# A change to a kernel

A Trainium2 kernel in Tile. Each change is traced through the code before it is run; then its result is given, and at the end why.

## The inputs

From the reference program:

~~~python
D_MODEL = 1024
BATCH = 1
SEQ = 1024
DEPTH = 1
CHUNK = 64
LEFT_CHUNKS = 8
BAND = (LEFT_CHUNKS + 1) * CHUNK
Q_BLOCK = 128
MLA_HEADS = 8
MLA_Q_RANK = 256
MLA_KV_RANK = 128
MLA_NOPE = 64
MLA_ROPE = 32
MLA_QK = MLA_NOPE + MLA_ROPE
MLA_V = 64
ROPE_THETA = 10000.0
CA_HEADS = 8
CA_HEAD_DIM = 64
REL_CLIP = 128
D_MIX = MLA_HEADS * MLA_V + CA_HEADS * CA_HEAD_DIM
D_IN = MLA_Q_RANK + MLA_KV_RANK + MLA_ROPE + 3 * CA_HEADS * CA_HEAD_DIM
D_FF = 2816
CONV_WIDTH = 3
N_MOD = 6
EPS = 1e-6
NEG_INF = -1e30
kernel_name = "hybrid_mla_chunkband_convffn_adaln"
_drawn_inputs = setup_inputs
def setup_inputs(seed: int = 0) -> dict:
    key = jax.random.key(seed)
    ks = jax.random.split(key, 24)
    f32 = jnp.float32
    def nrm(k, shape, fan_in):
        return jax.random.normal(k, shape, f32) * (fan_in ** -0.5)
    def gain(k, shape):
        return 1.0 + 0.05 * jax.random.normal(k, shape, f32)
    L = DEPTH
    x = jax.random.normal(ks[0], (BATCH, SEQ, D_MODEL), f32)
    c = jax.random.normal(ks[1], (BATCH, D_MODEL), f32)
    offsets = jax.random.randint(ks[2], (BATCH, 1), 0, 4096, dtype=jnp.int32)
    positions = (offsets + jnp.arange(SEQ, dtype=jnp.int32)[None, :]).astype(jnp.int32)
    return {
        "x": x,
        "c": c,
        "positions": positions,
        "w_ada": nrm(ks[3], (L, D_MODEL, N_MOD * D_MODEL), D_MODEL),
        "b_ada": 0.02 * jax.random.normal(ks[4], (L, N_MOD * D_MODEL), f32),
        "g_attn_norm": gain(ks[5], (L, D_MODEL)),
        "w_in": nrm(ks[6], (L, D_MODEL, D_IN), D_MODEL),
        "g_q_latent": gain(ks[7], (L, MLA_Q_RANK)),
        "g_kv_latent": gain(ks[8], (L, MLA_KV_RANK)),
        "w_q_up": nrm(ks[9], (L, MLA_Q_RANK, MLA_HEADS * MLA_QK), MLA_Q_RANK),
        "w_kv_up": nrm(ks[10], (L, MLA_KV_RANK, MLA_HEADS * (MLA_NOPE + MLA_V)), MLA_KV_RANK),
        "g_mla_q": gain(ks[11], (L, MLA_QK)),
        "g_mla_k": gain(ks[12], (L, MLA_QK)),
        "g_ca_q": gain(ks[13], (L, CA_HEAD_DIM)),
        "g_ca_k": gain(ks[14], (L, CA_HEAD_DIM)),
        "rel_bias": 0.5 * jax.random.normal(ks[15], (L, CA_HEADS, 2 * REL_CLIP + 1), f32),
        "w_out": nrm(ks[16], (L, D_MIX, D_MODEL), D_MIX),
        "g_mlp_norm": gain(ks[17], (L, D_MODEL)),
        "w_up": nrm(ks[18], (L, D_MODEL, 2 * D_FF), D_MODEL),
        "conv_w": nrm(ks[19], (L, CONV_WIDTH, 2 * D_FF), CONV_WIDTH),
        "conv_b": 0.02 * jax.random.normal(ks[20], (L, 2 * D_FF), f32),
        "w_down": nrm(ks[21], (L, D_FF, D_MODEL), D_FF),
    }
def setup_inputs(seed=0):
    import zlib
    import numpy as np
    out = dict(_drawn_inputs(seed))
    spreads = {}
    factors = {'g_attn_norm': 8.0,
     'g_q_latent': 8.0,
     'g_kv_latent': 5.771,
     'g_mla_q': 8.0,
     'g_mla_k': 8.0,
     'g_ca_q': 8.0,
     'g_ca_k': 8.0,
     'conv_b': 18.254,
     'g_mlp_norm': 6.295}
    for name, (base, spread) in spreads.items():
        noise = np.random.default_rng([zlib.crc32(name.encode()), seed]).standard_normal(out[name].shape)
        drawn = base * np.exp(spread * noise) if base else spread * noise
        out[name] = __import__('jax').numpy.asarray(drawn.astype(out[name].dtype))
    for name, factor in factors.items():
        out[name] = (out[name] * factor).astype(out[name].dtype)
    return out
~~~

## The kernel

This version passes the check below. Parts that the changes do not touch are left out, as marked.

~~~python
import math
from contextlib import ExitStack
import numpy as np
import concourse.bacc as bacc
import concourse.bass as bass
import concourse.tile as tile
from concourse import mybir
from concourse.bass_utils import run_bass_kernel_spmd
from concourse.masks import make_identity
F32 = mybir.dt.float32
F32R = mybir.dt.float32r
F16 = mybir.dt.float16
# ... lines 13 to 16 left out
AX = mybir.AxisListType
PSUM = bass.MemoryType.PSUM
MUL, ADD, SUB, MIN, MAX = ALU.mult, ALU.add, ALU.subtract, ALU.min, ALU.max
P = 128
D = 1024
S = 1024
NT = S // P
ND = D // P
# ... lines 25 to 27 left out
BIG = 1e30
QR, KVR, ROPE, NOPE, VD = 256, 128, 32, 64, 64
QK = NOPE + ROPE
HD = 64
# ... lines 32 to 44 stand in the diff
C_RB = 159
C_CV = 167
NC_PACK = C_CV + 44 * 4
TWO_PI = 2.0 * math.pi
# ... lines 49 to 51 left out
def layer_kernel(ctx, tc, I, out):
    nc = tc.nc
    pe, act, dve, pool, sp = nc.tensor, nc.scalar, nc.vector, nc.gpsimd, nc.sync
    def f32(ap):
        return ap.bitcast(F32)
    def scale_pool(o, i, s):
        pool.tensor_scalar(o, i, s, 1.0, op0=MUL, op1=MUL)
    def hi_of(eng, o, i):
        if eng == "a":
            act.activation(o, i, AF.Copy)
        elif eng == "p":
            pool.tensor_scalar(o, i, 1.0, 0.0, op0=MUL, op1=ADD)
        else:
            dve.tensor_copy(o, i)
    def lo_of(eng, o, i, hi):
        (pool if eng == "p" else dve).tensor_tensor(o, i, f32(hi), op=SUB)
    cst = ctx.enter_context(tc.tile_pool(name="cst", bufs=1))
    dram = ctx.enter_context(tc.tile_pool(name="dram", bufs=1, space=bass.MemoryType.DRAM))
    oT_d = dram.tile([ND, P, S], F32, name="oT_d")
    part_d = dram.tile([NT, P, D], F32, name="part_d")
    ga_d = dram.tile([P, D], F32, name="ga_d")
    x1_d = dram.tile([NT, P, D], F32, name="x1_d")
    g_d = dram.tile([NF, P, S], F32, name="g_d")
    pk = cst.tile([P, NC_PACK], F32, name="pk")
    sp.dma_start(pk[:], I["pack"])
    pos_i = cst.tile([P, NT], I32, name="pos_i")
    sp.dma_start(pos_i[:], I["pos"])
    ident = cst.tile([P, P], F32, name="ident")
    make_identity(nc, ident)
    ones = cst.tile([P, P], F32, name="ones")
# ... lines 82 to 87 stand in the diff
    gk_ca = cst.tile([P, 1], F32, name="gk_ca")
    dve.scalar_tensor_tensor(gk_ca[:], pk[:, C_CAQ:C_CAQ + 1], -(HD ** -0.5),
                             pk[:, C_CAK:C_CAK + 1], op0=MUL, op1=MUL)
    gk_m = cst.tile([P, 1], F32, name="gk_m")
    dve.scalar_tensor_tensor(gk_m[:QK], pk[:QK, C_MQ:C_MQ + 1], -(QK ** -0.5),
                             pk[:QK, C_MK:C_MK + 1], op0=MUL, op1=MUL)
    dve.memset(gk_m[NOPE:QK], -(QK ** -0.5))
    def rsqrt_mean(r, ss, n, cols=None):
        sc = ss if cols is None else ss[:, cols]
        pool.tensor_scalar(sc, sc, 1.0 / n, EPS, op0=MUL, op1=ADD)
        pool.tensor_tensor(r, ss, nhalf[:].to_broadcast(list(r.shape)), op=ALU.pow)
    right = tc.tile_pool(name="hw", bufs=1, side="right")
    hw = right.__enter__()
    att_pg = tc.tile_pool(name="apg", bufs=1, side="left")
    apg = att_pg.__enter__()
# ... lines 103 to 106 left out
    psA = tc.tile_pool(name="psA", bufs=1, space=PSUM)
    ps = psA.__enter__()
    startp = tc.tile_pool(name="start", bufs=1, side="left")
    st = startp.__enter__()
    def rtile(name, shape=(P, 512), dt=F32):
        return apg.tile(list(shape), dt, name=name, tag="R", bufs=4)
    def qtile(name):
        return apg.tile([P, 512], F32, name=name, tag="sq", bufs=2)
    def atile(name):
        return apg.tile([P, 256], F32, name=name, tag="A", bufs=3)
    def pgtile(shape, dt, name):
        return apg.tile(shape, dt, name=name, tag="pg", bufs=6)
    def gemm3(pt, pairs, start=True, stop=True):
        n = len(pairs)
        for i, (sh, sl, mh, ml) in enumerate(pairs):
            pe.matmul(pt, sh, mh, start=(start and i == 0), stop=False)
            pe.matmul(pt, sh, ml, start=False, stop=False)
            pe.matmul(pt, sl, mh, start=False, stop=(stop and i == n - 1))
    trail = []
    def gemm3_f(pt, pairs, step=GSTEP):
# ... lines 127 to 135 left out
    def load_w(name, src, ncol, he="a", ssw=None):
        tiles = []
        for k in range(ND):
            if ncol <= 256:
                w = hw.tile([P, 2, 256], F32R, name=f"{name}s{k}", tag="ws", bufs=16)
                hi, lo = w[:, 0, :ncol], w[:, 1, :ncol]
            else:
                wh = hw.tile([P, 512], F32R, name=f"{name}h{k}", tag="ws", bufs=16)
                wl = hw.tile([P, 512], F32R, name=f"{name}l{k}", tag="ws", bufs=16)
                hi, lo = wh[:, :ncol], wl[:, :ncol]
# ... lines 146 to 170 left out
    csb = st.tile([P, D], F32, name="csb")
    sp.dma_start(csb[:], I["c_rep"])
    act.activation(csb[:], csb[:], AF.Silu)
    bsc = st.tile([P, ND], F32, name="bsc")
    dve.tensor_scalar(bsc[:], pk[:, C_B + 8:C_B + 16], 1.0, None, op0=ADD)
    load_ada(0)
    for t in range(NT):
        xt = xs[t]
        junk = st.tile([P, D], mybir.dt.bfloat16, name=f"xj{t}", tag="hv", bufs=2)
        act.activation(junk[:], xt[:], AF.Square, accum_out=ssx[:, t:t + 1])
# ... lines 181 to 187 stand in the diff
            return buf[cnt[0] // 4 % 6][:, cnt[0] % 4]
        def rnd(src, q):
            o = T()
            dve.tensor_scalar(o, src, q, MAGIC, op0=MUL, op1=ADD)
            dve.tensor_scalar(o, o, MAGIC, None, op0=SUB)
            return o
        def fma(n, c, b):
            o = T()
            dve.scalar_tensor_tensor(o, n, c, b, op0=MUL, op1=ADD)
            return o
        p1 = _grid(TWO_PI, 2.0 ** -9)
# ... lines 199 to 212 left out
        nm = rnd(rem, 2.0 ** -8)
        lo = fma(nm, -(2.0 ** 8), rem)
        tot = reduce(lo)
        for n, w in ((nh, 2.0 ** 20), (nm, 2.0 ** 8)):
            c = w - round(w / TWO_PI) * TWO_PI
            c1 = _grid(c, 2.0 ** -9)
# ... lines 219 to 232 left out
        for tab, c0 in ((tabq, C_RQ), (tabk, C_RK)):
# ... lines 234 to 240 left out
    def mod_transpose(src, k, h, row, pspool, psum_tag, pb, hpool, tag, tmp, nbuf, heng, leng):
        pt = pspool.tile([P, 512], F32, name=f"ht_ps{row}_{k}_{h}", tag=psum_tag, bufs=pb)
        for j in range(4):
            pe.transpose(pt[:, j * P:(j + 1) * P], src(j), ident[:])
        pg = hpool.tile([P, 2, 512], F32R, name=f"hT{row}_{k}_{h}", tag=tag, bufs=nbuf)
        a, b = modT[:, row, k:k + 1], modT[:, row + 1, k:k + 1]
        v = tmp.tile([P, 512], F32, name=f"hv{row}_{k}_{h}", tag="hv", bufs=2)
        if heng == "a":
            act.activation(pg[:, 0], pt[:], AF.Identity, scale=a, bias=b)
        act.activation(v[:], pt[:], AF.Identity, scale=a, bias=b)
        if heng != "a":
            hi_of(heng, pg[:, 0], v[:])
        lo_of(leng, pg[:, 1], v[:], pg[:, 0])
# ... lines 254 to 260 stand in the diff
        tmp = cst.tile([P, 1], F32, name=f"adat{d}", tag="adat", bufs=2)
        for i, (init, o) in enumerate(((bsc[:, d:d + 1], tmp[:]), (pk[:, C_B + d:C_B + d + 1], modT[:, 1, d:d + 1]))):
            w = wada[2 * d + i]
            dve.tensor_tensor_reduce(w[:], w[:], csb[:], 1.0, init, MUL, ADD, accum_out=o)
        dve.tensor_tensor(modT[:, 0, d:d + 1], tmp[:], pk[:, C_GA + d:C_GA + d + 1], op=MUL)
        for h in range(2):
            hT[d, h] = mod_transpose(lambda j: xs[4 * h + j][:, d * P:(d + 1) * P], d, h, 0, ps, ("T", "pv")[h], 1,
                                     hw, "hT", st, 16, "ap"[h], "pv"[h])
# ... lines 269 to 277 stand in the diff
    def pow2_scale(nm, ssw, b2, n, fac):
        t = cst.tile([P, 3, ND], F32, name=f"vs{nm}")
        dve.tensor_tensor(t[:, 0, :n], ssw, b2, op=MUL)
        pt = ps.tile([P, 512], F32, name=f"vsp{nm}", tag="mm", bufs=2)
        pe.matmul(pt[:, :n], ones[:], t[:, 0, :n], start=True, stop=True)
        dve.tensor_reduce(t[:, 1, 0:1], pt[:, :n], axis=AX.X, op=ADD)
        dve.tensor_scalar(t[:, 1, 0:1], t[:, 1, 0:1], fac, 1e-30, op0=MUL, op1=ADD)
        pool.tensor_tensor(t[:, 1, 1:2], t[:, 1, 0:1], nhalf[:], op=ALU.pow)
        ab = cst.tile([P, 2], F32, name=f"vab{nm}")
        dve.tensor_scalar(t[:, 2, 0:1].bitcast(I32), t[:, 1, 1:2].bitcast(I32), 0x7F800000, None, op0=ALU.bitwise_and)
        dve.reciprocal(t[:, 2, 1:2], t[:, 2, 0:1])
# ... lines 289 to 295 stand in the diff
    hb2 = cst.tile([P, ND], F32, name="hb2")
    dve.tensor_tensor(hb2[:], modT[:, 0, :], modT[:, 0, :], op=MUL)
    dve.scalar_tensor_tensor(hb[:], hb[:], 1.0 / D, hb2[:], op0=MUL, op1=ADD)
    gb2 = cst.tile([P, 1], F32, name="gb2")
    dve.tensor_tensor(gb2[:], pk[:, C_GKL:C_GKL + 1], pk[:, C_GKL:C_GKL + 1], op=MUL)
    def qk_norm(src_psum, nm, qn, j0):
        raw = rtile(f"raw{nm}")
        act.activation(raw[:], src_psum, AF.Copy)
        sq = qtile(f"sq{nm}")
        act.activation(sq[:], raw[:], AF.Square)
        ss = cst.tile([P, 8], F32, name=f"ss{nm}", tag="ss", bufs=4)
        r = cst.tile([P, 8], F32, name=f"r{nm}", tag="rr", bufs=4)
        dve.tensor_reduce(ss[:], sq[:].rearrange("p (a b) -> p a b", a=8), axis=AX.X, op=ADD)
        rsqrt_mean(r[:], ss[:], HD)
        pool.tensor_tensor(qn[:, j0:j0 + 2, :].rearrange("p t (a b) -> p (t a) b", a=4),
                           raw[:].rearrange("p (a b) -> p a b", a=8),
                           r[:].unsqueeze(2).to_broadcast([P, 8, HD]), op=MUL)
    def proj2(pt, t0, w, ncol):
        for i in range(2):
            h, j = divmod(t0 + i, 4)
            sl = slice(j * P, (j + 1) * P)
            yield from gemm3_f(pt[:, i * ncol:(i + 1) * ncol],
                               [(hT[k, h][:, 0, sl], hT[k, h][:, 1, sl]) + w[k] for k in range(ND)])
    qns, vts = {}, {}
    def f_qk(p):
        w = load_w(f"wq{p}_", I["w_qk"][p], 256)
        for h in range(2):
            qns[p, h] = pgtile([P, 4, 256], F32, f"qn{p}_{h}")
        for t in range(0, NT, 2):
# ... lines 325 to 330 stand in the diff
        for t in range(0, NT, 2):
# ... lines 332 to 352 stand in the diff
                acc = atile(f"aacc{m}_{n}")
                c0 = m * D + n * 256
                for k in range(ND):
                    w = atile(f"aw{m}_{n}_{k}")
                    sp.dma_start(w[:], I["w_ada"][k * P:(k + 1) * P, c0:c0 + 256])
                    if k == 0:
                        dve.tensor_scalar(acc[:], w[:], cs[:, 0:1], None, op0=MUL)
                    else:
                        dve.scalar_tensor_tensor(acc[:], w[:], cs[:, k:k + 1], acc[:], op0=MUL, op1=ADD)
# ... lines 362 to 365 left out
                pt = ps.tile([P, 512], F32, name=f"p_ada{m}_{n}", tag="mm", bufs=2)
# ... lines 367 to 380 left out
    def gate_bcast(pt, acc, c0, w, alloc):
        br = alloc(f"brow{c0}")
# ... lines 383 to 395 left out
    def f_m():
        w = load_w("wm_", I["w_m"], NM)
        lat = {}
        for t in range(NT):
            h, j = divmod(t, 4)
            sl = slice(j * P, (j + 1) * P)
            pt = ps.tile([P, 512], F32, name=f"mp_{t}", tag="mm", bufs=2)
# ... lines 403 to 407 left out
            r = cst.tile([P, 2], F32, name=f"mr_{t}", tag="rr", bufs=4)
            act.activation(sq[:, :QR], raw[:, :QR], AF.Square, accum_out=ss[:, 0:1])
            act.activation(sq[:, QR:QR + KVR], raw[:, QR:QR + KVR], AF.Square, accum_out=ss[:, 1:2])
            act.activation(sq[:, QR + KVR:NM], raw[:, QR + KVR:NM], AF.Square, accum_out=ssr[:, t:t + 1])
            pool.tensor_scalar(ss[:, 0:1], ss[:, 0:1], 1.0 / QR, EPS, op0=MUL, op1=ADD)
            rsqrt_mean(r[:], ss[:], KVR, cols=slice(1, 2))
            pool.tensor_scalar(raw[:, :QR], raw[:, :QR], r[:, 0:1], 1.0, op0=MUL, op1=MUL)
            pool.tensor_scalar(raw[:, QR:QR + KVR], raw[:, QR:QR + KVR], r[:, 1:2], 1.0, op0=MUL, op1=MUL)
            rope_apply(kr[:, t:t + 1, :], raw[:, QR + KVR:NM].unsqueeze(1), tabk, t, 1, raw[:, NM:NM + 64])
# ... lines 417 to 423 stand in the diff
                    gain = pk[:, C_GQL + b:C_GQL + b + 1]
                    act.activation(pg[:, 0], ptt[:], AF.Copy, scale=gain)
                    dve.scalar_tensor_tensor(pg[:, 1], ptt[:], gain, f32(pg[:, 0]), op0=MUL, op1=SUB)
                    latT[b, h] = pg
                    yield 436
    G = {}
    def g4(shape, dt, name):
        return G["4"].tile(shape, dt, name=name, tag="G4", bufs=8)
    def g3(shape, dt, name):
        return G["3"].tile(shape, dt, name=name, tag="G3", bufs=16)
    mq, mk, mv = {}, {}, {}
    def f_up(gr):
        if gr == 0:
            right.__exit__(None, None, None)
            for i in "4v3":
                G["cm" + i] = tc.tile_pool(name="gp" + i, bufs=1, side="right", reuse_waits="tile")
# ... lines 440 to 448 left out
        raw = qtile(f"wkr{gr}")
# ... lines 450 to 452 left out
        act.activation(junk[:, 0:256].rearrange("p (a b) -> p a b", a=4),
                       raw[:].rearrange("p (a b) -> p a b", a=4)[:, :, NOPE:], AF.Square, accum_out=ssw[:])
        vscale["m", gr] = pow2_scale(f"m{gr}", ssw[:], gb2[:], 1, float(KVR))
        sc = vscale["m", gr][0]
        wk = g4([P, 2, 512], F32R, f"wk{gr}")
        hi_of("a", wk[:, 0], raw[:])
        lo_of("p", wk[:, 1], raw[:], wk[:, 0])
        for t in range(NT):
            h, j = divmod(t, 4)
            sl = slice(j * P, (j + 1) * P)
# ... lines 463 to 469 stand in the diff
            raw = rtile(f"uqr{gr}_{t}")
            act.activation(raw[:, :384], pt[:, :384], AF.Copy)
            sq = qtile(f"usq{gr}_{t}")
            act.activation(sq[:, :384], raw[:, :384], AF.Square)
            ss = cst.tile([P, 4], F32, name=f"uss{gr}_{t}", tag="ss", bufs=4)
            r = cst.tile([P, 4], F32, name=f"ur{gr}_{t}", tag="rr", bufs=4)
            dve.tensor_reduce(ss[:], sq[:, :384].rearrange("p (a b) -> p a b", a=4), axis=AX.X, op=ADD)
            rsqrt_mean(r[:], ss[:], QK)
            q_t = mq[gr, t // 2][:, t % 2]
            dve.tensor_tensor(q_t, raw[:, :384].rearrange("p (a b) -> p a b", a=4),
                              r[:].unsqueeze(2).to_broadcast([P, 4, QK]), op=MUL)
            rope_apply(q_t[:, :, NOPE:], q_t[:, :, NOPE:], tabq, t, 4, raw[:, 0:256])
            pt = ps.tile([P, 512], F32, name=f"ku{gr}_{t}", tag="mm", bufs=2)
            yield from gemm3_f(pt[:], [(latT[2, h][:, 0, sl], latT[2, h][:, 1, sl], wk[:, 0], wk[:, 1])])
            p4 = pt[:].rearrange("p (a b) -> p a b", a=4)
# ... lines 485 to 493 stand in the diff
            r = cst.tile([P, 4], F32, name=f"kr{gr}_{t}", tag="rr", bufs=4)
            dve.tensor_reduce(ss[:], s3, axis=AX.X, op=ADD)
            pool.tensor_tensor(ss[:], ss[:], ssr[:, t:t + 1].to_broadcast([P, 4]), op=ADD)
            rsqrt_mean(r[:], ss[:], QK)
            k_t = mk[gr, t // 2][:, t % 2]
            dve.tensor_tensor(k_t[:, :, 0:NOPE], r3, r[:].unsqueeze(2).to_broadcast([P, 4, NOPE]), op=MUL)
            pool.tensor_tensor(k_t[:, :, NOPE:], kr[:, t:t + 1, :].to_broadcast([P, 4, ROPE]),
# ... lines 501 to 512 left out
    def f_oca():
        for n in range(2):
            ws = load_wo(4, n, "a", "p")
            for t in range(NT):
                lo = rtile(f"cl{t}_{n}", (P, 4, P), F32R)
                hi = rtile(f"ch{t}_{n}", (P, 4, P), F32R)
                sp.dma_start(f32(lo[:]), oT_d[4:8, :, t * P:(t + 1) * P].rearrange("k p t -> p k t"))
                hi_of("a", hi[:], f32(lo[:]))
                lo_of("p", lo[:], f32(lo[:]), hi[:])
                pt = ps.tile([P, 512], F32, name=f"oc{t}_{n}", tag="mm", bufs=2)
                yield from gemm3_f(pt[:], [(hi[:, k], lo[:, k], ws[k][:, 0], ws[k][:, 1]) for k in range(4)])
# ... lines 524 to 672 stand in the diff
               ("m", f_m()), ("up0", f_up(0)), ("up1", f_up(1)), ("oca", f_oca())]
    done = set()
    side = [f_ada()]
    nside = [0]
    def fill_step():
        while fillers:
            key, gen = fillers[0]
            try:
                c = next(gen)
            except StopIteration:
                done.add(key)
                fillers.pop(0)
                continue
            if key not in ("v0", "up0", "up1", "oca"):
                nside[0] += c
                while nside[0] > 2000:
# ... lines 689 to 692 left out
    def need(keys):
        for k in keys:
            while k not in done:
                fill_step()
                if not fillers:
                    break
    debt = [0.0]
    def pace(cost, ratio):
        debt[0] += cost * ratio
        while debt[0] > 0:
            c = fill_step()
            if c is None:
# ... lines 705 to 727 stand in the diff
    wo = [load_wo(0, n, "a", "v" if n else "p") for n in range(2)]
    att.__exit__(None, None, None)
    att_pg.__exit__(None, None, None)
    psA.__exit__(None, None, None)
    G["cm3"].__exit__(None, None, None)
    G["cmv"].__exit__(None, None, None)
# ... lines 734 to 746 left out
        pt = ps2.tile([P, 512], F32, name=f"ht_ps2_{k}_{h}", tag="hT", bufs=2)
# ... lines 748 to 752 left out
    def bpage(nm, k, v, le):
        pg = hpools[-1].tile([P, 2, 512], F32R, name=f"{nm}_{k}")
# ... lines 755 to 762 left out
    for t in range(NT):
        lo = gb.tile([P, 4, P], F32R, name=f"ol{t}", tag="ol", bufs=3)
        hi = gb.tile([P, 4, P], F32R, name=f"oh{t}", tag="oh", bufs=3)
# ... lines 766 to 770 left out
        pa = gb.tile([P, D], F32, name=f"pa{t}", tag="pa", bufs=3)
        sp.dma_start(pa[:], part_d[t])
        pt = ps2.tile([P, 1024], F32, name=f"op{t}", tag="op", bufs=3)
# ... lines 774 to 814 left out
        return mp.tile(list(shape), dt, name=name, tag=tag, bufs=MB[tag])
# ... lines 816 to 835 left out
    def product(pt, w, b):
        for k in range(4):
            sh, sl = w[:, 0, k * P:(k + 1) * P], w[:, 1, k * P:(k + 1) * P]
            pg = B[b, k]
# ... lines 840 to 849 left out
    def ff_tile(j):
        raw = []
# ... lines 852 to 856 left out
        p1, p5, p6 = (bank(n, f"{n}_{j}") for n in ("p1", "p5", "p6"))
# ... lines 858 to 919 left out
def _inputs(a):
# ... lines 921 to 929 left out
    inv = np.array([1.0, 0.5623413324356079, 0.3162277638912201, 0.17782793939113617, 0.10000000149011612,
# ... lines 931 to 933 left out
    rb = f("rel_bias")
    cw, cb = f("conv_w"), f("conv_b")
    conv = np.stack([cw[0], cw[1], cw[2], cb], 0).reshape(4, 44, P).transpose(2, 1, 0).reshape(P, 176)
    pack = np.concatenate([
        cols(a["c"][0]), cols(f("g_attn_norm")), cols(f("g_mlp_norm")), cols(f("b_ada")),
        cols(f("g_q_latent")), cols(f("g_kv_latent")),
        np.tile(f("g_ca_q"), 2)[:, None], np.tile(f("g_ca_k"), 2)[:, None],
        pad(f("g_mla_q")), pad(f("g_mla_k")), rep(inv),
        rep(f("g_mla_q")[NOPE:]), rep(f("g_mla_k")[NOPE:]), rep(rb[:, 256]), conv], axis=1)
    q, kk = np.arange(P)[:, None], np.arange(256)[None, :]
    idx = np.clip(q + P - kk, -128, 128) + 128
    w_in = f("w_in")
    ca = w_in[:, NM:].reshape(ND, P, 3, 4, 2, HD)
    qk = ca[:, :, :2].transpose(3, 1, 0, 2, 4, 5).reshape(4, P, ND, 256)
    v = ca[:, :, 2].reshape(ND, P, 2, 256).transpose(2, 1, 0, 3)
    wa = f("w_ada")
    wa_a = np.stack([wa[:, D:2 * D], wa[:, :D]], 1).reshape(D, 2, ND, P).transpose(2, 1, 3, 0)
# ... lines 951 to 957 stand in the diff
        "w_out": f("w_out"),
        "w_up": f("w_up").reshape(ND, P, 2 * NF, P).transpose(2, 1, 0, 3),
        "w_down": f("w_down"),
    }
    return {k: np.ascontiguousarray(v) for k, v in d.items()}
def build(arrays):
    nc = bacc.Bacc("TRN2", target_bir_lowering=False, num_devices=1)
    I = {k: nc.dram_tensor(k, v.shape, mybir.dt.from_np(v.dtype), kind="ExternalInput").ap()
# ... lines 966 to 976 left out
~~~

## The check

Each version is built for the chip and then run in the instruction-level simulator with its race detector on. The run must end, and the outputs must be finite and agree with the reference within bounds. A version can fail by a data race, a semaphore race, a deadlock, NaN or inf, wrong values, a read of memory that it has not written, or a refusal by the build. The simulator fills memory that was never written with NaN and refuses most reads of bytes that still belong to an earlier tile. Tile gives a tile its slot at its first write; tiles of one tag take their slots in the order in which the code first writes them, while other ready work may be reordered; a deadlock over slots is found when the kernel is built.

## Change 1, to the kernel above

~~~diff
--- before.py
+++ after.py
@@ -32,13 +32,12 @@
 NM = QR + KVR + ROPE
 GRP = 2
 GSTEP, LAG = 2, 4
-DEPTH = 3
-OFF_S, OFF_P, OFF_V = 400, 200, 200
-P_BUFS, HL_BUFS, PT_BUFS, TB = 3, 3, 3, 1
-MODE_C = "1111"
-MODE_M = "1111"
-PSCALE, VSCALE = 2.0 ** 15, 2.0 ** 14
-R_CA, R_MLA = 1.9, 0.5
+DEPTH = 2
+OFF_S, OFF_V = 400, 200
+TB = 1
+HI_ON, HL_BUFS = "pa", 3
+PSCALE, VSCALE = 2.0 ** 4, 2.0 ** 14
+R_CA, R_MLA = 1.35, 0.45
 C_C, C_GA, C_GM, C_B, C_GQL, C_GKL = 0, 8, 16, 24, 72, 74
 C_CAQ, C_CAK, C_MQ, C_MK = 75, 76, 77, 78
 C_INV, C_RQ, C_RK = 79, 95, 127
@@ -82,6 +81,8 @@
     pool.memset(ones[:], 1.0)
     nhalf = cst.tile([P, 1], F32, name="nhalf")
     pool.memset(nhalf[:], -0.5)
+    nlps = cst.tile([P, 1], F32, name="nlps")
+    pool.memset(nlps[:], -math.log(PSCALE))
     modT = cst.tile([P, 4, ND], F32, name="modT")
     cs = cst.tile([P, ND], F32, name="cs")
     act.activation(cs[:], pk[:, C_C:C_C + ND], AF.Silu)
@@ -181,7 +182,7 @@
         rsqrt_mean(rx[:, t:t + 1], ssx[:, t:t + 1], D)
         dve.tensor_scalar(xt[:], xt[:], rx[:, t:t + 1], None, op0=MUL)
     def rope_tables():
-        buf = [apg.tile([P, 4, NT, 16], F32, name=f"rt{i}", tag="v16", bufs=6) for i in range(6)]
+        buf = [st.tile([P, 4, NT, 16], F32, name=f"rt{i}") for i in range(6)]
         cnt = [-1]
         def T():
             cnt[0] += 1
@@ -254,7 +255,9 @@
         return pg
     hT = {}
     wqk = load_w("wq0_", I["w_qk"][0], 256)
-    qk0 = [ps.tile([P, 1024], F32, name=f"qk0_{i}", tag="S", bufs=2) for i in range(2)]
+    qk0s = ps.tile([P, 1024], F32, name="qk0_s", tag="S", bufs=1)
+    qk0t = [ps.tile([P, 512], F32, name=f"qk0_{i}", tag="ST", bufs=2) for i in range(2)]
+    qk0 = [qk0s[:, :512], qk0s[:, 512:], qk0t[0][:], qk0t[1][:]]
     for d in range(ND):
         if d + 1 < ND:
             load_ada(d + 1)
@@ -269,9 +272,10 @@
         for t in range(NT):
             h, j = divmod(t, 4)
             sl = slice(j * P, (j + 1) * P)
-            gemm3(qk0[h][:, j * 256:(j + 1) * 256],
+            gemm3(qk0[t // 2][:, (j % 2) * 256:(j % 2 + 1) * 256],
                   [(hT[d, h][:, 0, sl], hT[d, h][:, 1, sl]) + wqk[d]], start=(d == 0 and j % 2 == 0), stop=(d == ND - 1 and j % 2 == 1))
     startp.__exit__(None, None, None)
+    act.preload_act_table_set("natural_log_exp_and_others")
     att = tc.tile_pool(name="att", bufs=1, side="left", reuse_waits="tile")
     at = att.__enter__()
     vscale = {}
@@ -289,7 +293,7 @@
         dve.tensor_scalar(t[:, 2, 1:2], t[:, 2, 1:2], 1.0001, None, op0=MUL)
         dve.tensor_scalar(t[:, 2, 1:2].bitcast(I32), t[:, 2, 1:2].bitcast(I32), 0x7F800000, None, op0=ALU.bitwise_and)
         dve.tensor_scalar(ab[:, 0:1], t[:, 2, 0:1], VSCALE, None, op0=MUL)
-        dve.tensor_scalar(ab[:, 1:2], t[:, 2, 1:2], 1.0 / (VSCALE * PSCALE), None, op0=MUL)
+        dve.tensor_scalar(ab[:, 1:2], t[:, 2, 1:2], 1.0 / VSCALE, None, op0=MUL)
         return ab[:, 0:1], ab[:, 1:2]
     hb = cst.tile([P, ND], F32, name="hb")
     dve.tensor_tensor(hb[:], modT[:, 1, :], modT[:, 1, :], op=MUL)
@@ -325,6 +329,16 @@
             pt = ps.tile([P, 512], F32, name=f"ipq{p}_{t}", tag="mm", bufs=2)
             yield from proj2(pt, t, w, 256)
             qk_norm(pt[:], f"{p}_{t}", qns[p, t // 4], t % 4)
+    def v_tile(pl, name, tag, bufs):
+        v = pl.tile([P, 4, 2, 3, 64], F16, name=name, tag=tag, bufs=bufs)
+        pool.memset(v[:, :, 0, 1], 1.0)
+        pool.memset(v[:, :, 1, 1], 0.0)
+        return v
+    def v_set(v, x, src, sc):
+        hi, lo = v[:, x, 0, 0:3:2], v[:, x, 1, 0:3:2]
+        act.activation(hi, src, AF.Copy, scale=sc)
+        for c in range(2):
+            dve.scalar_tensor_tensor(lo[:, c], src[:, c], sc, hi[:, c], op0=MUL, op1=SUB)
     def f_v(pp):
         ssw = cst.tile([P, ND], F32, name=f"ssw{pp}")
         w = load_w(f"wv{pp}_", I["w_v"][pp], 256, ssw=ssw)
@@ -332,21 +346,19 @@
             h, j = divmod(t, 4)
             if j == 0:
                 for i in range(2):
-                    vts[2 * pp + i, h] = apg.tile([P, 4, 2, 2, 64], F16, name=f"v{2 * pp + i}_{h}", tag="v16", bufs=6)
+                    vts[2 * pp + i, h] = v_tile(at, f"v{2 * pp + i}_{h}", "v16", 6)
             pt = ps.tile([P, 512], F32, name=f"ipv{pp}_{t}", tag="mm", bufs=2)
             yield from proj2(pt, t, w, 256)
             if t == 0:
                 vscale["c", pp] = pow2_scale(f"c{pp}", ssw[:], hb[:], ND, 2.0 * D)
                 sc = vscale["c", pp][0]
             for i in range(2):
-                vt = vts[2 * pp + i, h][:, j:j + 2]
                 src = pt[:].rearrange("p (t q a b) -> p t q a b", t=2, q=2, a=2)[:, :, i]
-                act.activation(vt[:, :, :, 0, :], src, AF.Copy, scale=sc)
-                dve.scalar_tensor_tensor(vt[:, :, :, 1, :], src, sc, vt[:, :, :, 0, :], op0=MUL, op1=SUB)
+                v_set(vts[2 * pp + i, h], slice(j, j + 2), src, sc)
     for h in range(2):
         qns[0, h] = pgtile([P, 4, 256], F32, f"qn0_{h}")
         for j in range(0, 4, 2):
-            qk_norm(qk0[h][:, j * 256:(j + 2) * 256], f"0_{4 * h + j}", qns[0, h], j)
+            qk_norm(qk0[2 * h + j // 2], f"0_{4 * h + j}", qns[0, h], j)
     def f_ada():
         for m in (2, 3, 4):
             for n in range(4):
@@ -417,7 +429,7 @@
             lat[t] = raw
             if j == 3:
                 for b in range(3):
-                    ptt = ps.tile([P, 512], F32, name=f"lt_ps{h}_{b}", tag="T", bufs=TB)
+                    ptt = ps.tile([P, 512], F32, name=f"lt_ps{h}_{b}", tag="mm", bufs=2)
                     for jj in range(4):
                         pe.transpose(ptt[:, jj * P:(jj + 1) * P], lat[4 * h + jj][:, b * P:(b + 1) * P], ident[:])
                     pg = pgtile([P, 2, 512], F32R, f"latT{h}_{b}")
@@ -463,7 +475,7 @@
             if t % 2 == 0:
                 mq[gr, t // 2] = g3([P, 2, 4, QK], F32, f"qn{gr}_{t}")
                 mk[gr, t // 2] = g3([P, 2, 4, QK], F32, f"kn{gr}_{t}")
-                mv[gr, t // 2] = G["v"].tile([P, 2, 4, 2, 64], F16, name=f"vt{gr}_{t}", tag="Gv", bufs=8)
+                mv[gr, t // 2] = v_tile(G["v"], f"vt{gr}_{t}", "Gv", 8)
             pt = ps.tile([P, 512], F32, name=f"qu{gr}_{t}", tag="mm", bufs=2)
             yield from gemm3_f(pt[:, :384], [(latT[k, h][:, 0, sl], latT[k, h][:, 1, sl], wq[k][:, 0, :384], wq[k][:, 1, :384])
                                 for k in range(2)])
@@ -485,9 +497,8 @@
             raw = rtile(f"kraw{gr}_{t}")
             r3 = raw[:, :256].rearrange("p (a b) -> p a b", a=4)
             act.activation(r3, p4[:, :, 0:NOPE], AF.Copy)
-            v_t = mv[gr, t // 2][:, t % 2]
-            act.activation(v_t[:, :, 0, :], p4[:, :, NOPE:], AF.Copy, scale=sc)
-            dve.scalar_tensor_tensor(v_t[:, :, 1, :], p4[:, :, NOPE:], sc, v_t[:, :, 0, :], op0=MUL, op1=SUB)
+            v_set(mv[gr, t // 2], slice(2 * (t % 2), 2 * (t % 2) + 2),
+                  p4[:, :, NOPE:].rearrange("p (c o) b -> p c o b", c=2), sc)
             s3 = raw[:, 256:512].rearrange("p (a b) -> p a b", a=4)
             act.activation(s3, r3, AF.Square)
             ss = cst.tile([P, 4], F32, name=f"kss{gr}_{t}", tag="ss", bufs=4)
@@ -524,149 +535,210 @@
                 o = qtile(f"co{t}_{n}")
                 act.activation(o[:], pt[:], AF.Copy)
                 sp.dma_start(part_d[t][:, n * 512:(n + 1) * 512], o[:])
-    def qk_page(src, name, rows, tag, bufs, gain):
-        pt = ps.tile([P, 512], F32, name=f"{name}_ps", tag="T", bufs=TB)
+    NK, NQ = 3, 2
+    kts = [at.tile([P, 2, 512], F32R, name=f"kt{i}") for i in range(NK)]
+    qts = [at.tile([P, 2, 512], F32R, name=f"qt{i}") for i in range(NQ)]
+    identr = at.tile([P, P], F32R, name="identr")
+    dve.tensor_copy(identr[:], ident[:])
+    mk_q = at.tile([P, P], F32R, name="mk_q")
+    mk_k = at.tile([P, P], F32R, name="mk_k")
+    for m_ in (mk_q, mk_k):
+        pool.memset(f32(m_[:]), 0.0)
+    pool.memset(f32(mk_q[0:1, 0:64]), 1.0)
+    pool.memset(f32(mk_q[32:33, 64:128]), 1.0)
+    pool.memset(f32(mk_k[32:33, 0:64]), BIG)
+    mz = at.tile([P, QK + 4], F32, name="mz")
+    for x in kts:
+        pool.memset(f32(x[64:65, 1]), 1.0)
+    pool.memset(mz[:], 0.0)
+    def turned(src, rows, nm):
+        pt = ps.tile([P, 512], F32, name=f"{nm}_ps", tag="T", bufs=TB)
         for j in range(4):
             pe.transpose(pt[:rows, j * P:(j + 1) * P], src(j), ident[:])
-        pg = at.tile([P, 2, 512], F32R, name=name, tag=tag, bufs=bufs)
-        if gain is None:
-            act.activation(pg[:rows, 0], pt[:rows], AF.Copy)
-            dve.tensor_tensor(pg[:rows, 1], pt[:rows], f32(pg[:rows, 0]), op=SUB)
-        else:
-            act.activation(pg[:rows, 0], pt[:rows], AF.Copy, scale=gain)
-            dve.scalar_tensor_tensor(pg[:rows, 1], pt[:rows], gain, f32(pg[:rows, 0]), op0=MUL, op1=SUB)
-        return pg
+        return pt
+    cnt = [0]
+    biases = {}
+    kpages = {}
+    def load_bias(hd):
+        rb = pk[:, C_RB + hd:C_RB + hd + 1]
+        raw = at.tile([P, 256], F32, name=f"biasg{hd}", tag="br", bufs=1)[:]
+        sp.dma_start(raw, I["bias"][hd])
+        bg = at.tile([P, 256], F32R, name=f"bg{hd}", tag="bg", bufs=1)
+        dve.tensor_scalar(bg[:], raw, rb, -1.0, op0=SUB, op1=MUL)
+        pool.memset(f32(bg[0:64, 192:256]), BIG)
+        raw = at.tile([P, 256], F32, name=f"biast{hd}", tag="br", bufs=1)[:]
+        sp.dma_start(raw, I["bias_t"][hd])
+        dve.tensor_scalar(raw, raw, rb, -1.0, op0=SUB, op1=MUL)
+        pool.memset(raw[64:128, 0:64], BIG)
+        bt = at.tile([P, 2, 256], F32R, name=f"bt{hd}", tag="bt", bufs=1)
+        hi_of("a", bt[:, 0], raw)
+        lo_of("p", bt[:, 1], raw, bt[:, 0])
+        biases[hd] = bg, bt
     class Unit:
-        def __init__(u, nm, base, rows, pages, vst, g, band, bias, odd, dst_d, vs):
-            u.nm, u.base, u.rows, u.pages, u.vst, u.g = nm, base, rows, pages, vst, g
-            u.band, u.bias, u.odd, u.dst_d, u.vs = band, bias, odd, dst_d, vs
-            u.pt = {}
-        def scores(u, i):
-            qpg, kpgs = u.pages()
-            bias = u.bias() if u.band else None
+        def __init__(u, n, nm, g, band, odd, vst, dst_d, vs):
+            u.n, u.nm, u.g, u.band, u.odd, u.vst, u.dst_d, u.vs = n, nm, g, band, odd, vst, dst_d, vs
+            u.q = qts[n % NQ]
+            u.k = kts[n % NK]
+            kpages[nm, g] = u.k
+            u.row, u.slot = (64, 1) if band else (QK, 0)
+            order = [0, 1, 2, 3] if g == 0 else ([3, 4, 2, 5, 1, 6, 0, 7] if band else list(range(8)))
+            u.blocks = [(b, max(b, 4 * g), min(b + 4, 4 * g + 3) if band else 4 * g + 3) for b in order]
+            u.hl = {}
+            u.first = False
+        def kpage(u, b):
+            return kpages[u.nm, b // 4]
+        def guard(u, j):
+            i = 4 * u.g + j
             lo = max(0, i - 4) if u.band else 0
             n = (i - lo + 1) * P
-            nm = f"{u.nm}_{i}"
-            rsum = cst.tile([P, 1], F32, name=f"rs{nm}", tag="rsum", bufs=4)
-            ri = cst.tile([P, 1], F32, name=f"ri{nm}", tag="ri", bufs=4)
+            n0 = max(0, min(4, i + 1) - lo) * P
+            n1 = n - n0
+            c0 = 512 - n0 if n1 else 0
+            segs = [(c0, lo * P, n0, 0)] if n0 else []
+            if n1:
+                segs.append((512, max(lo, 4) * P - 512, n1, 1))
+            q = slice(j * P, (j + 1) * P)
+            rows = P if u.band else QK
             with tc.high_priority(offset=OFF_S):
-                s = ps.tile([P, 1024], F32, name=f"s{nm}", tag="S", bufs=2)
-                n0 = max(0, min(4, i + 1) - lo) * P
-                n1 = n - n0
-                c0 = 512 - n0 if n1 else 0
-                segs = [(c0, lo * P, n0, 0)] if n0 else []
-                if n1:
-                    segs.append((512, max(lo, 4) * P - 512, n1, 1))
-                q = slice((i % 4) * P, (i % 4 + 1) * P)
-                rs_ = slice(u.base, u.base + u.rows)
-                for a in range(2):
-                    for c, ko, w, kh in segs:
-                        for b in range(2 - a):
-                            last = pe.matmul(s[:, c:c + w], qpg[rs_, a, q], kpgs[kh][rs_, b, ko:ko + w],
-                                             start=(a == 0 and b == 0), stop=(a == 1))
+                s = ps.tile([P, 1024], F32, name=f"s{u.nm}_{i}", tag="S", bufs=1)
+                last = None
+                for x, (c, ko, w, kh) in enumerate(segs):
+                    last = pe.matmul(s[:, c:c + w], u.q[:rows, 0, q], kpages[u.nm, kh][:rows, 0, ko:ko + w],
+                                     start=True, stop=True)
+                if u.band:
+                    bg = biases[u.hd][0]
+                    w = min(n, 256)
+                    pc = [(c0 + n - w, 256 - w, w)] if (n1 == 0 or n1 >= 256) else \
+                        [(c0 + n - 256, 0, 128), (c0 + n - 128, 128, 128)]
+                    for c, bo, w in pc:
+                        last = pe.matmul(s[:, c:c + w], identr[:], bg[:, bo:bo + w], start=False, stop=True,
+                                         skip_group_check=True)
                 trail.append(last.ins)
-                sv = s[:, c0:c0 + n]
-                m = cst.tile([P, 1], F32, name=f"m{nm}", tag="m", bufs=4)
                 if u.band:
                     if i >= 4:
-                        dve.memset(sv[64:128, 0:64], BIG)
-                    w = min(n, 256)
-                    if n > 256:
-                        m0 = cst.tile([P, 1], F32, name=f"m0{nm}", tag="m0", bufs=4)
-                        dve.tensor_reduce(m0[:], sv[:, :n - 256], axis=AX.X, op=MIN)
-                        init = m0[:]
-                    else:
-                        init = 3e38
-                    dve.tensor_tensor_reduce(sv[:, n - w:n], sv[:, n - w:n], bias[:, 256 - w:256], 1.0, init,
-                                             ADD, MIN, accum_out=m[:])
+                        dve.memset(s[64:128, c0:c0 + 64], BIG)
                 else:
-                    dve.memset(sv[0:64, n - 64:n], BIG)
-                    dve.tensor_reduce(m[:], sv, axis=AX.X, op=MIN)
-                pieces = [(0, n)] if n <= 640 else [(0, 512), (512, n)]
-                if n <= 640:
-                    pr = at.tile([P, 640], F32, name=f"P{nm}", tag="P", bufs=P_BUFS)
+                    dve.memset(s[0:64, c0 + n - 64:c0 + n], BIG)
+                dve.tensor_reduce(mz[:, QK + j:QK + j + 1], s[:, c0:c0 + n], axis=AX.X, op=MIN)
+            return sum(w / 2.4 + 12 for _, _, w, _ in segs) + (110 if u.band else 0)
+        def mrow(u):
+            r = u.row
+            with tc.high_priority(offset=OFF_S):
+                pt = turned(lambda j: mz[:, QK + j - r:QK + j + 1], r + 1, f"mr{u.nm}_{u.g}")
+                act.activation(u.q[r:r + 1, u.slot], pt[r:r + 1], AF.Identity, scale=-1.0, bias=nlps[r:r + 1])
+            return 4 * 110
+        def st(u, x):
+            b, t0, t1 = u.blocks[x]
+            w = (t1 - t0 + 1) * P
+            kt = u.kpage(b)
+            kc = slice((b % 4) * P, (b % 4 + 1) * P)
+            qc = slice((t0 - 4 * u.g) * P, (t0 - 4 * u.g) * P + w)
+            nm = f"{u.nm}_{u.g}_{b}"
+            r = u.row
+            with tc.high_priority(offset=OFF_S):
+                if u.first and x == 0:
+                    pool.memset(f32(mk_k[32:33, 0:64]), 0.0)
+                    pool.memset(f32(mk_k[0:1, 64:128]), BIG)
+                s = ps.tile([P, 512], F32, name=f"t{nm}", tag="ST", bufs=2)
+                todo = []
+                if u.band:
+                    todo.append((0, w, kt[:, 0, kc], u.q[:, 0, qc]))
+                    todo.append((0, w, kt[:r + 1, 1, kc], u.q[:r + 1, 1, qc]))
+                    if b >= t0:
+                        bt = biases[u.hd][1]
+                        wb = min(256, w)
+                        todo += [(0, wb, identr[:], bt[:, a, :wb]) for a in range(2)]
+                    elif b + 1 >= t0:
+                        bt = biases[u.hd][1]
+                        todo += [(0, P, identr[:], bt[:, a, P:2 * P]) for a in range(2)]
+                    if t1 == b + 4:
+                        todo.append((w - P, w, mk_k[:], mk_q[:]))
                 else:
-                    pr = pgtile([P, 1024], F32, f"P{nm}")
-                act.activation(pr[:, :n], sv, AF.Exp, bias=m[:], scale=-1.0, accum_out=rsum[:, 0:1])
-            with tc.high_priority(offset=OFF_P):
-                dve.reciprocal(ri[:], rsum[:, 0:1])
-                dve.tensor_scalar(ri[:], ri[:], PSCALE, None, op0=MUL)
-                u.pt[i] = []
-                for x, (p0, p1) in enumerate(pieces):
-                    w = p1 - p0
-                    hl = at.tile([P, 1280], F16, name=f"hl{nm}_{x}", tag="HL", bufs=HL_BUFS)
-                    pp = pr[:, p0:p1]
-                    cnt[0] += 1
-                    mode = (MODE_C if u.band else MODE_M)[cnt[0] % 4]
-                    if mode == "2":
-                        scale_pool(pp, pp, ri[:])
-                        act.activation(hl[:, :w], pp, AF.Copy)
-                        pool.tensor_tensor(hl[:, w:2 * w], pp, hl[:, :w], op=SUB)
-                    else:
-                        if mode == "1":
-                            scale_pool(hl[:, :w], pp, ri[:])
-                        else:
-                            act.activation(hl[:, :w], pp, AF.Copy, scale=ri[:])
-                        dve.scalar_tensor_tensor(hl[:, w:2 * w], pp, ri[:], hl[:, :w], op0=MUL, op1=SUB)
-                    tt = at.tile([P, 10, P], F16, name=f"PT{nm}_{x}", tag="PT", bufs=PT_BUFS)
-                    sp.dma_start_transpose(tt[:, :2 * w // P, :], hl[:, :2 * w])
-                    u.pt[i].append((tt, lo + p0 // P, w // P))
-            return sum(3 * max(107, w / 2.4) for _, _, w, _ in segs)
-        def values(u, i):
-            if i % 4 == 0:
-                u.pv = ps.tile([P, 512], F32, name=f"pv{u.nm}_{u.g}", tag="pv", bufs=1)
-            c = slice((i % 4) * P, (i % 4 + 1) * P)
-            todo = [(lo + j, tt[:, h * nk + j, :]) for tt, lo, nk in u.pt[i] for j in range(nk) for h in range(2)]
+                    todo.append((0, w, kt[:r + 1, 0, kc], u.q[:r + 1, 0, qc]))
+                    todo.append((0, w, kt[:r, 0, kc], u.q[:r, 1, qc]))
+                    todo.append((0, w, kt[:r, 1, kc], u.q[:r, 0, qc]))
+                    if b >= t0:
+                        todo.append((0, P, mk_k[:], mk_q[:]))
+                todo.append(todo.pop(1))
+                for y, (c0, c1, l, m) in enumerate(todo):
+                    last = pe.matmul(s[:, c0:c1], l, m, start=(y == 0), stop=(y == len(todo) - 1))
+                trail.append(last.ins)
+                p = at.tile([P, 512], F32, name=f"p{nm}", tag="P", bufs=2)
+                act.activation(p[:, :w], s[:, :w], AF.Exp, scale=-1.0)
+                hl = at.tile([P, 2, 512], F16, name=f"hl{nm}", tag="HL", bufs=HL_BUFS)
+                cnt[0] += 1
+                if HI_ON[cnt[0] % len(HI_ON)] == "a":
+                    act.activation(hl[:, 0, :w], s[:, :w], AF.Exp, scale=-1.0)
+                else:
+                    hi_of("p", hl[:, 0, :w], p[:, :w])
+                dve.tensor_tensor(hl[:, 1, :w], p[:, :w], hl[:, 0, :w], op=SUB)
+                u.hl[x] = hl
+            return sum(max(107, (c1 - c0) / 2.4 + 12) for c0, c1, _, _ in todo)
+        def val(u, x):
+            b, t0, t1 = u.blocks[x]
+            w = (t1 - t0 + 1) * P
+            c = slice((t0 - 4 * u.g) * P, (t0 - 4 * u.g) * P + w)
+            v, y = u.vst(b)
+            w1, w2 = (v[:, y, a, u.odd:u.odd + 2].rearrange("p c b -> p (c b)") for a in range(2))
+            hl = u.hl.pop(x)
             with tc.high_priority(offset=OFF_V):
-                for x, (j, mov) in enumerate(todo):
-                    last = pe.matmul(u.pv[:, c], u.vst(j), mov, start=(x == 0), stop=(x == len(todo) - 1))
+                if x == 0:
+                    u.pv = ps.tile([P, 512], F32, name=f"pv{u.nm}_{u.g}", tag="pv", bufs=1)
+                end = x == len(u.blocks) - 1
+                pe.matmul(u.pv[:, c], w1, hl[:, 0, :w], start=(x == 0), stop=False)
+                pe.matmul(u.pv[:, c], w1, hl[:, 1, :w], start=False, stop=False)
+                last = pe.matmul(u.pv[:, c], w2, hl[:, 0, :w], start=False, stop=end)
                 trail.append(last.ins)
-                if i % 4 == 3:
-                    sb = at.tile([P, 512], F32, name=f"sb{u.nm}_{u.g}", tag="sb", bufs=1)
-                    dst = at.tile([P, 512], F32, name=f"o{u.nm}_{u.g}", tag="o", bufs=1)
+                if end:
+                    ri = at.tile([P, 512], F32, name=f"ri{u.nm}_{u.g}", tag="ri", bufs=1)
                     r0, r1 = (slice(64, 128), slice(0, 64)) if u.odd else (slice(0, 64), slice(64, 128))
-                    inv = vscale[u.vs][1]
-                    act.activation(sb[r0], u.pv[r1], AF.Copy, scale=inv[r1])
-                    dve.scalar_tensor_tensor(dst[r0], u.pv[r0], inv[r0], sb[r0], op0=MUL, op1=ADD)
-                    sp.dma_start(u.dst_d[r0, u.g * 512:(u.g + 1) * 512], dst[r0])
-            return 56 * len(todo)
-    cnt = [0]
-    biases = {}
-    def load_bias(hd):
-        b = apg.tile([P, 256], F32, name=f"bias{hd}", tag="bias", bufs=2)
-        sp.dma_start(b[:], I["bias"][hd])
-        dve.tensor_scalar(b[:], b[:], pk[:, C_RB + hd:C_RB + hd + 1], -1.0, op0=SUB, op1=MUL)
-        dve.memset(b[0:64, 192:256], BIG)
-        biases[hd] = b
-    pages = {}
-    def ca_unit(p, g, o):
+                    act.activation(ri[r0], u.pv[r1], AF.Ln)
+                    act.activation(ri[r0], ri[r0], AF.Exp, scale=-1.0)
+                    dve.scalar_tensor_tensor(ri[r0], u.pv[r0], vscale[u.vs][1][r0], ri[r0], op0=MUL, op1=MUL)
+                    sp.dma_start(u.dst_d[:, u.g * 512:(u.g + 1) * 512], ri[r0])
+            return 3 * (w / 2.4 + 3)
+    def ca_unit(n, p, o, g):
+        u = Unit(n, f"c{p}{o}", g, True, o, lambda b: (vts[p, b // 4], b % 4),
+                 oT_d[4 + p][64 * o:64 * o + 64], ("c", p // 2))
+        u.hd = 2 * p + o
         def prep():
-            if g == 0:
-                load_bias(2 * p + o)
-            if o == 0:
-                q = qk_page(lambda j: qns[p, g][:, j, 0:128], f"q{p}_{g}", P, "Q", 2, None)
-                k = qk_page(lambda j: qns[p, g][:, j, 128:256], f"k{p}_{g}", P, "K", 3, gk_ca[:])
-                pages["c", p, g] = (q, k)
-        u = Unit(f"c{p}{o}", 64 * o, 64,
-                 lambda: (pages["c", p, g][0], [pages["c", p, i][1] for i in range(g + 1)]),
-                 lambda j: vts[p, j // 4][:, j % 4, o].rearrange("p a b -> p (a b)"),
-                 g, True, lambda: biases[2 * p + o], o, oT_d[4 + p], ("c", p // 2))
+            with tc.high_priority(offset=OFF_S):
+                if g == 0:
+                    load_bias(u.hd)
+                qn = qns[p, g]
+                head = lambda off: lambda j: qn[:, j, off + 64 * o:off + 64 * o + 64]
+                pt = turned(head(0), 64, f"q{p}{o}_{g}")
+                act.activation(u.q[0:64, 0], pt[0:64], AF.Copy)
+                act.activation(u.q[64:128, 0], pt[0:64], AF.Copy)
+                dve.tensor_tensor(u.q[0:64, 1], pt[0:64], f32(u.q[0:64, 0]), op=SUB)
+                pt = turned(head(128), 64, f"k{p}{o}_{g}")
+                gk = gk_ca[0:64]
+                act.activation(u.k[0:64, 0], pt[0:64], AF.Copy, scale=gk)
+                hi_of("p", u.k[0:64, 1], f32(u.k[0:64, 0]))
+                dve.scalar_tensor_tensor(u.k[64:128, 0], pt[0:64], gk, f32(u.k[0:64, 0]), op0=MUL, op1=SUB)
+            return 8 * 110
         u.prep = prep
         u.need = [f"qk{p}"] if p else []
         u.needv = [f"v{p // 2}"]
         return u
-    def mla_unit(gr, hh, g):
-        o = hh % 2
+    def mla_unit(n, gr, hh, g):
+        u = Unit(n, f"m{gr}{hh}", g, False, hh % 2,
+                 lambda b: (mv[gr, b // 2], 2 * (b % 2) + hh // 2),
+                 oT_d[2 * gr + hh // 2][64 * (hh % 2):64 * (hh % 2) + 64], ("m", gr))
         def prep():
-            q = qk_page(lambda j: mq[gr, (4 * g + j) // 2][:, j % 2, hh, :], f"mq{gr}{hh}_{g}", QK, "Q", 2, None)
-            k = qk_page(lambda j: mk[gr, (4 * g + j) // 2][:, j % 2, hh, :], f"mk{gr}{hh}_{g}", QK, "K", 3, gk_m[:QK])
-            pages[gr, hh, g] = (q, k)
-        u = Unit(f"m{gr}{hh}", 0, QK,
-                 lambda: (pages[gr, hh, g][0], [pages[gr, hh, i][1] for i in range(g + 1)]),
-                 lambda j: mv[gr, j // 2][:, j % 2, hh].rearrange("p a b -> p (a b)"),
-                 g, False, None, o, oT_d[2 * gr + hh // 2], ("m", gr))
+            with tc.high_priority(offset=OFF_S):
+                pt = turned(lambda j: mq[gr, (4 * g + j) // 2][:, j % 2, hh, :], QK, f"mq{gr}{hh}_{g}")
+                act.activation(u.q[:QK, 0], pt[:QK], AF.Copy)
+                dve.tensor_tensor(u.q[:QK, 1], pt[:QK], f32(u.q[:QK, 0]), op=SUB)
+                pt = turned(lambda j: mk[gr, (4 * g + j) // 2][:, j % 2, hh, :], QK, f"mk{gr}{hh}_{g}")
+                if gr == 0 and hh < 2:
+                    pool.memset(f32(u.k[QK:QK + 1, 0]), 1.0)
+                act.activation(u.k[:QK, 0], pt[:QK], AF.Copy, scale=gk_m[:QK])
+                dve.scalar_tensor_tensor(u.k[:QK, 1], pt[:QK], gk_m[:QK], f32(u.k[:QK, 0]), op0=MUL, op1=SUB)
+            return 8 * 110
         u.prep = prep
-        u.need = [f"up{gr}"] if g == 0 else ["up1"]
+        u.first = gr == hh == g == 0
+        u.need = [f"up{gr}"]
         u.needv = []
         return u
     fillers = [("v0", f_v(0)), ("qk1", f_qk(1)), ("qk2", f_qk(2)), ("v1", f_v(1)), ("qk3", f_qk(3)),
@@ -705,23 +777,42 @@
                 debt[0] = 0.0
                 return
             debt[0] -= c
-    units = [ca_unit(p, g, o) for p in range(4) for g in range(2) for o in range(2)]
-    units += [mla_unit(gr, hh, g) for gr in range(2) for hh in range(4) for g in range(2)]
-    tiles = [(u, i) for u in units for i in range(4 * u.g, 4 * u.g + 4)]
+    specs = [(ca_unit, p, o, g) for p in range(4) for o in range(2) for g in range(2)]
+    specs += [(mla_unit, gr, hh, g) for gr in range(2) for hh in range(4) for g in range(2)]
+    units = [f(n, *x) for n, (f, *x) in enumerate(specs)]
+    U = len(units)
+    late = []
+    def ready(u):
+        need(u.need)
+        return u.prep()
+    def value():
+        u, x = late.pop(0)
+        if x == 0:
+            need(u.needv)
+        return u.val(x)
     for _ in range(16):
         fill_step()
-    for n in range(len(tiles) + DEPTH):
-        if n < len(tiles):
-            u, i = tiles[n]
-            if i % 4 == 0:
-                need(u.need)
-                u.prep()
-            pace(u.scores(i), R_CA if u.band else R_MLA)
-        if n >= DEPTH:
-            u, i = tiles[n - DEPTH]
-            if i % 4 == 0:
-                need(u.needv)
-            pace(u.values(i), R_CA if u.band else R_MLA)
+    ready(units[0])
+    for j in range(4):
+        units[0].guard(j)
+    units[0].mrow()
+    for n, u in enumerate(units):
+        tasks = []
+        if n + 1 < U:
+            v = units[n + 1]
+            tasks += [lambda v=v: ready(v)] + [lambda j=j, v=v: v.guard(j) for j in range(4)] + [v.mrow]
+        nb = len(u.blocks)
+        ratio = R_CA if u.band else R_MLA
+        for x in range(nb):
+            cost = u.st(x)
+            late.append((u, x))
+            if len(late) > DEPTH:
+                cost += value()
+            while len(tasks) > 6 * (nb - 1 - x) // nb:
+                cost += tasks.pop(0)()
+            pace(cost, ratio)
+    while late:
+        pace(value(), R_MLA)
     need(["oca"])
     for _ in side[0]:
         pass
@@ -951,7 +1042,7 @@
     d = {
         "c_rep": rep(a["c"][0]), "pack": pack, "pos": np.ascontiguousarray(a["positions"][0].reshape(NT, P).T),
         "x": a["x"][0], "w_ada": wa, "b_ada": a["b_ada"],
-        "bias": rb[:, idx],
+        "bias": rb[:, idx], "bias_t": rb[:, np.clip(kk - q, -128, 128) + 128],
         "w_qk": qk, "w_v": v, "w_ada_a": wa_a, "w_m": w_in[:, :NM].reshape(ND, P, NM).transpose(1, 0, 2),
         "w_qu": f("w_q_up").reshape(2, P, 2, 384).transpose(2, 1, 0, 3),
         "w_kvu": f("w_kv_up").reshape(P, 2, 512).transpose(1, 0, 2),
~~~

### Trace

1. The diff in order.
 - Constants: DEPTH 2, HL_BUFS 3, PSCALE 2^4, R_CA 1.35, R_MLA 0.45.
 - `nlps` is new, one column.
 - Rope buffers move from apg tag "v16" to `st`.
 - qk0 becomes one [P,1024] "S" tile plus two "ST" tiles.
 - A table-set preload is added, and PSCALE leaves the inverse scale.
 - V tiles become [4,2,3,64] with a column block of ones (`v_tile`, `v_set`).
 - `lt_ps` moves from "T" to "mm".
 - `Unit` is rewritten: `guard`, `mrow`, `st`, `val`, over fixed `kts`, `qts`, `mk_q`, `mk_k`, `mz`.
 - Bias is loaded twice, `bias_t` being a new input.
 - The unit order and driver loop change.

2. PSUM banks. "S" bufs=1 takes 2, "ST" 2, "mm" 2, "T" 1, "pv" 1: eight, as before (4+2+1+1). qk0: tile t goes to `qk0[t // 2]`, column half j%2, and `start=(d == 0 and j % 2 == 0)` gives one clearing matmul per bank. The other half finds its bits clear and overwrites. `qk0[2 * h + j // 2]` reads indices 0 to 3. Correct.

3. Guard segments. Band i=4: lo=0, n=640, n0=512, n1=128, c0=0; bias pieces (384,0,128) and (512,128,128), neither crossing a bank. i=5: c0=128, n1=256, piece (512,0,256). i=0: (0,128,128). These matmuls use start=False on columns the segment has just written, so they add; the Trainium skill's PSUM page says a matmul without the first flag accumulates where the bit is set. Each segment has its own bank, so neither clears the other.

4. Row of the minimum. For band r=64, `mz[:, QK + j - r:QK + j + 1]` is columns 32+j to 96+j, so transposed row 64 is column QK+j. For MLA r=96 it is columns j to 96+j; the last index is 99 in a tile of 100. `mz` is zeroed first, so no column is unwritten.

5. Rows of q and k. Band: q slot 0 holds qh twice, k slot 0 holds kh over kl, k slot 1 holds kh and a one in row 64, q slot 1 holds ql and -m-ln 16. The sum is qh·kh+qh·kl+ql·kh-m-ln 16, so exp of its negative is at most about 16, safe in fp16. MLA needs k row 96 of slot 0 to be one: `if gr == 0 and hh < 2` covers n=16,17,18,19, that is kts 1,2,0,1. All three pages are set before their first `st`.

6. Page reuse. Is a page overwritten while needed? A g=1 unit n reads pages n%3 and (n-1)%3; the prep of n+1 writes (n+1)%3. q has two pages, and `val` reads none. Distinct.

7. Masks. `mk_k[32,0:64]` with `mk_q[32,64:128]` masks early keys against late queries in block t1==b+4, matching the guard's `s[64:128, c0:c0 + 64]`. Before the first MLA `st` that row is zeroed and row 0 set, masking keys 64..127 against queries 0..63. The diagonal band mask is in `raw[64:128, 0:64]`. `kk - q` there is query minus key, consistent with `q + P - kk`.

8. Accumulation coverage. `todo.append(todo.pop(1))` leaves a full-width matmul first and last. For g=1 band the first block is b=3, t 4 to 7, w=512, so `start` writes all of pv; g=0 starts with b=0, w=512; MLA with b=0, w=512. The end block carries stop. No column is read unwritten.

9. V layout. `v[:, y, a, u.odd:u.odd + 2]` is [V0, ones] or [ones, V1], 128 contiguous. Row sums land in r1 and values in r0. The lo half has zeros in the middle. Both `v_set` sources are [p,2,2,64]; for MLA the index 2*(b%2)+hh//2 matches "(c o)". PSCALE cancels through Ln and Exp(-).

10. Slots. `load_bias` of the next head is traced at x=0 of the current g=1 unit, while `bt` has one buffer and later `st` calls still read the old one. Does this close a cycle? The new write waits for release, after the old tile's accessors; those depend on ST, P, HL and pages of unit n, none on the new `bt`. The new guards need only `bg`, whose old readers were earlier. HL: three live at most, since a value follows once `late` exceeds 2. `lt_ps` in "mm" may wait for a pg slot held by qns; band units use no "mm" tile beyond the earlier fillers, so they proceed.

11. Space in bytes. at: kts 12288, qts 8192, identr and masks 1536, mz 416, bias 4096, P 4096, HL 6144, ri 2048, v16 18432: 57248. G pools: 32768+24576+49152=106496. apg tags: 39936. Sum 203680 of about 212,800 before cst and unseen tiles. The old version's same sum is 47616+14336+98304+39936=200192, so growth is 3488, less 512 for four removed cst tags. The remaining roughly 9,100 must hold cst (about 4 KiB from printed tiles) and the unseen rope tables; the total cannot be formed fully.

12. Filler order. f_oca reads `oT_d[4:8]`; is it traced before the last band unit writes? By printed cost formulas a head costs about 6.2+10.3 us, eight heads 131, times 1.35 about 177, plus early forced steps. Fillers before oca are about 164 at bare N/2.4 per matmul. That would let oca begin too soon. The costs that `gemm3_f` yields are in lines left out, as is the end of `fill_step`; a modest per-matmul overhead moves the sum past the boundary. This stays open, and the verdict cannot rest on it.

13. Operands. Pool touches only SBUF (`hi_of("p", ...)` reads p or k). No new Vector op has two PSUM tensor inputs. PSUM writes by Vector are fp32. `f32(...)` memsets write exact values into F32R tiles; the Trainium skill does not say how the builder treats that.

14. Weighing. Arithmetic, masks, banks and page rotation close. The riskiest new access is the one-buffer `bt` rewrite, closed by release after all accessors. Open risks are oca traced ahead of its data (NaN) and space. A pass is the forecast, with moderate confidence.

Verdict before the run: it passes the check (chance of passing: 62 in 100).

### Result

The version produced NaN or inf.

~~~text
NonfiniteError: oT_d_60 has 8192 nan elements, 12.5%
~~~

## Trying a fix

Step 12 left this open. The 65536 elements (8192 being 12.5%) match one `oT_d[4:8]` read in `f_oca`, 4*128*128; the NaN part is 64*128, one head. Likely head 7, last in `specs`. A repair must hold `oca` back until unit 15's closing `val`.

~~~diff
--- before.py
+++ after.py
@@ -743,5 +743,5 @@
         return u
     fillers = [("v0", f_v(0)), ("qk1", f_qk(1)), ("qk2", f_qk(2)), ("v1", f_v(1)), ("qk3", f_qk(3)),
-               ("m", f_m()), ("up0", f_up(0)), ("up1", f_up(1)), ("oca", f_oca())]
+               ("m", f_m()), ("up0", f_up(0)), ("up1", f_up(1))]
     done = set()
     side = [f_ada()]
@@ -790,5 +790,8 @@
         if x == 0:
             need(u.needv)
-        return u.val(x)
+        c = u.val(x)
+        if u is units[15] and x == len(u.blocks) - 1:
+            fillers.append(("oca", f_oca()))
+        return c
     for _ in range(16):
         fill_step()
~~~

Units 0 to 15 are the band units and values run in that order, so every `oT_d[4:8]` store is traced before `f_oca` begins. `oca` still follows `up1`, and the final `need(["oca"])` finds it queued. No tile or byte is added. An empty `fillers` list likely makes `fill_step` return None, which `pace` accepts. The remaining risk is a fault hidden in the MLA units or a changed slot order; it looks smaller than the fault closed. Chance of passing: 83 in 100.

The patched version passed the check.

The pass bears out that `oca` ran too early; which head was missing stays inferred. "last in `specs`" is false: MLA specs follow, and head 7 is the last band head. The remark on `fill_step` guessed at left-out lines. The patch cures the fault in the simulator (not run on a chip). It gives up tracing tiles 0 to 3 of `oca` during unit 15, and its fixed `units[15]` would need mending if `specs` changed.

## Why change 1 failed

The rule follows from the code and Tile's access tracking: dependencies run in traced order. A load traced before the store has no earlier write to wait for; Tile makes the later store wait for the load. The earlier kernel prints no gate either: only its pacing, `R_CA` 1.9 over other costs and order, kept `oca` late. A chip would be harmed: the load precedes the store in the program and fetches old DRAM bytes (not run).

The trace in hindsight. Step 12 found the place and then dropped it: "This stays open, and the verdict cannot rest on it." Its sums recount: about 6.15 and 10.25 us for the two units of a head, 131 for eight heads, 177 at 1.35, against about 164 of bare filler matmul time. The budget exceeded the fillers, so the printed numbers leaned toward failure. A "modest per-matmul overhead" was then allowed to rescue it.

The stronger fact needed no cost at all: the printed part of `fill_step`, the `late` queue and `f_oca` hold no test that ties the load to the last band store, and the diff changed the ratios, costs and unit order that kept them apart. Step 14 named the NaN risk correctly but ranked the closed `bt` rewrite above it as the riskiest access. The space doubt of step 11 did not materialise: the build produced a program, and the patched version, which adds no tile, passed.

To carry over. When a change retunes pacing or unit costs around generators that read DRAM written by other traced work, look for an explicit gate that puts the read after the last write in traced order; if only a ratio separates them, compare the two budgets and treat an overshoot as a likely fault.
